# A change to a kernel

A Trainium2 kernel in raw Bass. Each change is traced through the code before it is run; then its result is given, and at the end why.

## The inputs

From the reference program:

~~~python
D_MODEL = 1024
BATCH = 1
SEQ = 256
DEPTH = 1
MEM_LEN = 256
MEM_HEADS = 4
MEM_HEAD_DIM = D_MODEL // MEM_HEADS
A_HEADS = 8
A_HEAD_DIM = 64
A_WIDTH = A_HEADS * A_HEAD_DIM
MOBA_BLOCK = 256
MOBA_TOPK = 3
B_HEADS = 4
B_QK_DIM = 64
B_V_DIM = 2 * B_QK_DIM
B_QK_WIDTH = B_HEADS * 2 * B_QK_DIM
B_WIDTH = B_HEADS * B_V_DIM
MIX_WIDTH = A_WIDTH + B_WIDTH
IN_WIDTH = 3 * A_WIDTH + 2 * B_QK_WIDTH + B_WIDTH
IN_SPLITS = [A_WIDTH, 2 * A_WIDTH, 3 * A_WIDTH, 3 * A_WIDTH + B_QK_WIDTH, 3 * A_WIDTH + 2 * B_QK_WIDTH]
N_ATT_HEADS = A_HEADS + B_HEADS
REL_BUCKETS = 32
REL_MAX_DIST = 128
D_FF = -(-8 * D_MODEL // (3 * 256)) * 256
Q_BLOCK = 128
EPS = 1e-6
NEG_INF = -1e30
DEPTH_2 = 2
N_A = DEPTH_2 // 2
N_B = DEPTH_2 - N_A
N_MEM = 256
HEAD_DIM = 64
RWKV_HEADS = 12
RWKV_DIM = RWKV_HEADS * HEAD_DIM
MEM_DIM = MEM_HEADS * HEAD_DIM
MIX_WIDTH_2 = RWKV_DIM + MEM_DIM
DECAY_LORA = 64
AAA_LORA = 64
MV_LORA = 32
GATE_LORA = 128
A_IN = RWKV_IN + MEM_DIM
MLA_HEADS = 12
def setup_inputs(seed=0):
    out = dict(first_inputs(seed))
    for name, value in second_inputs(seed + 1).items():
        if name != "x":
            out[name + "_2"] = value
    return out
def setup_inputs(seed=0):
    import zlib
    import numpy as np
    out = dict(_drawn_inputs(seed))
    spreads = {}
    factors = {'moba_out_g': 3.377,
     'diff_subln_g': 3.821,
     'cross_norm_g': 8.0,
     'mem_norm_g': 8.0,
     'ffn_norm_g': 3.448,
     'mem_norm_g_2': 8.0,
     'a_norm1_g_2': 2.951,
     'a_aaa_bias_2': 3.092,
     'a_lnx_g_2': 6.161,
     'a_lnx_b_2': 4.619,
     'a_norm2_g_2': 3.496,
     'kv_norm_g_2': 8.0,
     'kv_latent_g_2': 8.0,
     'b_norm1_g_2': 8.0,
     'b_q_norm_g_2': 8.0,
     'b_norm2_g_2': 4.796,
     'final_norm_g_2': 2.857}
    for name, (base, spread) in spreads.items():
        noise = np.random.default_rng([zlib.crc32(name.encode()), seed]).standard_normal(out[name].shape)
        drawn = base * np.exp(spread * noise) if base else spread * noise
        out[name] = __import__('jax').numpy.asarray(drawn.astype(out[name].dtype))
    for name, factor in factors.items():
        out[name] = (out[name] * factor).astype(out[name].dtype)
    return out
~~~

## The kernel

This version passes the check below. Parts that the changes do not touch are left out, as marked.

~~~python
import math
import numpy as np
import concourse.bass as bass
from concourse import mybir
F32 = mybir.dt.float32
F32R = mybir.dt.float32r
I32 = mybir.dt.int32
ACT = mybir.ActivationFunctionType
ALU = mybir.AluOpType
AX = mybir.AxisListType
P = 128
S = 256
NT = S // P
# ... lines 14 to 21 left out
RING = 4
# ... lines 23 to 26 left out
RWB = RW // P
C = 64
NC = S // C
# ... lines 30 to 35 left out
class Signal:
    def __init__(self, nc, name, step=1, **stages):
        self.sem, self.step = nc.alloc_semaphore(name), step
        self.first, self.count, at = {}, stages, 0
        for stage, n in stages.items():
            self.first[stage] = at
            at += n
    def at(self, stage, n):
        assert 0 <= n < self.count[stage], (stage, n)
        return self.sem, self.step * (self.first[stage] + n + 1)
    def all(self, stage):
        return self.at(stage, self.count[stage] - 1)
# ... lines 48 to 50 left out
    def at(self, chain, n):
        return self.chains[chain].at("all", n)
    def all(self, chain):
        return self.chains[chain].all("all")
    def of(self, chain):
        return self.chains[chain].sem
class Steps:
    def __init__(self, nc, engine, name):
        self.engine, self.sem, self.n = engine, nc.alloc_semaphore(name), 0
    def mark(self, instruction):
        instruction.then_inc(self.sem, 1)
        self.n += 1
        return self.n
    def so_far(self):
        return self.sem, self.n
JOBS = {}
# ... lines 67 to 94 left out
RESIDUAL = {"out0": "cross", "out1": "cross", "co0": "ffn0", "co1": "ffn0", "aout0": "ffn1", "aout1": "ffn1",
            "bout0": "ffn2", "bout1": "ffn2", "ff0": "n1", "ff1": "kvb", "ff2": "last"}
SOURCE = {"out": "mixed", "co": "oc", "aout": "amix", "bout": "bmix"}
def schedule():
    units, of = [], {}
    for name, job in JOBS.items():
        of[name] = []
# ... lines 102 to 113 left out
            way_back(NPAIR - 1)
            continue
# ... lines 116 to 122 stand in the diff
    return units, of
GAINS = {n: (i, name, w) for i, (n, name, w) in enumerate((
# ... lines 125 to 130 left out
ATTENTIONS = {"a": (8, 1, True), "b": (4, 2, True), "c": (4, 1, False), "m0": (4, 1, False), "m1": (4, 1, False),
              "l": (12, 1, True)}
FULL = [(0, 0, 4), (1, 0, 4), (0, 4, 4), (1, 4, 4)]
TURNS = {"mix": FULL, "mem": FULL, "mixed": FULL, "mem2": FULL, "oc": FULL, "lat": [(0, 0, 2), (1, 0, 2)],
         "qlat": [(0, 0, 4), (1, 0, 4)], "bmix": FULL}
SPLITS = {"cross": 1, "ffn0": 1, "n1": 1, "ffn1": 1, "kvb": 2, "ffn2": 1}
class Kernel:
    def __init__(self, nc, t, out_dram, total_units):
        self.nc, self.t, self.out_dram = nc, t, out_dram
        self.units, self.of = schedule()
        self.total_units = total_units
# ... lines 142 to 150 left out
        self.hi_done = nc.alloc_semaphore("weights_hi")
        self.lo_done = nc.alloc_semaphore("weights_lo")
        self.used = nc.alloc_semaphore("weights_used")
# ... lines 154 to 190 left out
        self.turned = Signal(nc, "blocks_turned", **turns)
        self.ch_hi = Signal(nc, "channels_hi", **turns)
        self.ch_lo = Signal(nc, "channels_lo", **turns)
        self.x_gained = Signal(nc, "channels_gained", mix=4, mem=4, mem2=4)
        self.x_kept = Signal(nc, "residual_kept", mix=4)
        rows = [n for n, j in JOBS.items() if len(j) == 5 and n not in RESIDUAL and n[:3] != "ain"]
# ... lines 197 to 200 left out
        self.blocks = Signal(nc, "channel_blocks_made", **{n: (3 if n[:2] == "ff" else 0 if n == "ain5" else 1)
                                                           for n in JOBS if n in RESIDUAL or n[:3] == "ain"})
# ... lines 203 to 211 left out
        self.ht_turned = Signal(nc, "heads_turned", qk_a=4, qk_b=4, ck=4, cq=4, mk0=1, mk1=1, v=4, m1=1, l=12)
# ... lines 213 to 224 left out
    def rw_signals(self):
# ... lines 226 to 230 left out
        self.pool_once = Signal(nc, "pool_made", ident=1, half=1, ones=2, blocks=1, raw0=1, sig0=1, reset=1, causal=1, k_rot=2)
# ... lines 232 to 242 left out
        self.xt_v = ChainSignal(nc, "inverse_ts_added", both)
        self.x_v = ChainSignal(nc, "inverses_turned", both)
        self.kb_p = Signal(nc, "key_rows_turned", chunk=2 * (NC - 1))
        self.kb_a = Signal(nc, "key_rows_kept", chunk=2 * (NC - 1))
        self.rhs_p = ChainSignal(nc, "rhs_made", NC)
        self.rhs_a = ChainSignal(nc, "rhs_kept", NC)
        self.av_p = Signal(nc, "rhs_of_values_made", chunk=2 * (NC - 1))
        self.u_p = ChainSignal(nc, "u_made", NC)
        self.u_a = ChainSignal(nc, "u_kept", NC)
# ... lines 252 to 267 stand in the diff
    def sb(self, name, shape, dtype=F32):
        return self.nc.alloc_sbuf_tensor(name, shape, dtype)
# ... lines 270 to 273 left out
    def memory(self):
# ... lines 275 to 278 left out
        self.w_lo = nc.alloc_sbuf_tensor_at("w_lo", [P, RING, UNIT], F32R, offset=ring_at)
        self.w_hi = self.sb("w_hi", [P, RING, UNIT], F32R)
        self.x, self.xn = self.sb("x", [P, KT, S]), self.sb("xn", [P, NT, D])
        at = nc.sbuf_base + (-nc.sbuf_base) % 64
# ... lines 283 to 285 left out
        self.XG = nc.alloc_sbuf_tensor_at("x_channels_gained", [P, KT, S], F32, offset=at + 4 * KT * S)
# ... lines 287 to 294 left out
        self.cols = self.sb("cols", [P, 64])
# ... lines 296 to 300 left out
        self.same_head, self.centring = self.sb("same_head", [P, P]), self.sb("centring", [P, P])
        self.lnx_eps, self.unit = self.sb("lnx_eps", [P, 1]), self.sb("unit", [P, C])
# ... lines 303 to 313 left out
        self.bank = [nc.alloc_psum_tensor(f"bank{b}", [P, 512], F32)[:, :] for b in range(8)]
# ... lines 315 to 318 left out
        self.line, self.bias = work("bias_lines", 16, [P, NH, RL]), work("bias", 64, [P, NH, 384])
# ... lines 320 to 328 left out
        self.OC = {n: (work(f"{n}_channels_hi", kb, [P, KT, S], F32R), work(f"{n}_channels_lo", kb + 8, [P, KT, S], F32R))
                   for n, kb in (("mixed", 64), ("oc", 8), ("bmix", 8))}
# ... lines 331 to 342 left out
        self.gates, self.values = work("gates", 54, [P, 2, 2, S]), work("values", 58, [P, 2, 2, S])
# ... lines 344 to 347 left out
        self.sh, self.qmT = work("shifted", 48, [P, SHB, S]), work("memory_queries", 94, [P, 2, S])
        self.kk, self.lr = work("removal_key", 68, [P, RWB, S]), work("learning_rate", 74, [P, RWB, S])
# ... lines 350 to 354 left out
        self.ar, self.bk = work("a_and_r", 24, [P, RWB, NC, 2 * C]), work("b_and_k", 36, [P, RWB, NC, 2 * C])
        self.gate, self.gated = work("gate", 8, [P, RWB, S]), in_channels("gate_and_gain", 6.125, [P, RWB, S])
        self.rest = self.xn[:, :, 0:RW].rearrange("p t (j s) -> p j t s", s=S)
        self.vu = work("v_and_u", 84.5, [P, NC, RW])
# ... lines 359 to 364 left out
        self.rhs, self.state = work("rhs", 44, [P, 2, RWB, C]), work("state", 80, [P, NC, RWB, C])
        self.ys = [self.gains[0][:, 0:RWB * C], self.gains[0][:, RWB * C:2 * RWB * C]]
        self.ys += [x[:, :, :].rearrange("p b t -> p (b t)") for x in self.xi]
        self.ysq = [self.gains[1][:, 0:RWB * C], self.gains[1][:, RWB * C:2 * RWB * C]]
# ... lines 369 to 379 left out
        _, _, c0, width, _ = JOBS[name]
# ... lines 381 to 391 left out
    def turn_bank(self, stage, n):
        return (0, 1)[n % 2] if stage == "mem" else 4 + n
    def gain_cols(self, name, b=None):
        c0 = CHANNEL_GAINS[name][0]
        return self.gcols[:, c0:c0 + KT] if b is None else self.gcols[:, c0 + b:c0 + b + 1]
# ... lines 397 to 403 left out
        if stage in ROW_NORMS:
# ... lines 405 to 408 left out
    def product_block(self, name, m):
        return self.product_bank(name, m // 2)[:, (m % 2) * S:(m % 2 + 1) * S]
# ... lines 411 to 414 left out
        n, step, bias = ATTENTIONS[tag]
# ... lines 416 to 439 left out
        at, w = {"a": (0, 64), "b": (512, P), "c": (0, 256), "l": (0, 64)}.get(tag, (RW, 64))
# ... lines 441 to 444 left out
        n, step, _, _, total, _ = self.attention(tag)
# ... lines 446 to 452 left out
        if stage in ("qk_a", "qk_b"):
            return 4 + n % 2
        return {"mk0": 4, "mk1": 5, "m1": 6}.get(stage, 4 + n % 6 % 4)
    def scale_of(self, tag):
# ... lines 457 to 462 stand in the diff
for _n, _w in (("a_shift_mu_2", SHB * P), ("a_decay_bias_2", RW), ("a_aaa_bias_2", RW), ("a_k_k_2", RW), ("a_k_a_2", RW),
# ... lines 464 to 466 left out
def recurrence_order():
    order = []
    for level in range(1, LEVELS + 1):
        order += [("first", 0, level), ("first", 1, level)]
# ... lines 471 to 488 stand in the diff
        return nc.tensor.matmul(out, lhs, rhs, start=start, stop=stop)
    def warm(n, b):
        for _ in range(n):
            nc.tensor.transpose(bank[b][:, 0:P], ident, ident)
    def turns(stage, groups, *after):
        for sem, value in after:
# ... lines 495 to 504 left out
    def turned_ready(stage, tok, kk, low):
        n = next(n for n, g in enumerate(TURNS[stage]) if g[0] == tok and g[1] <= kk < g[1] + g[2])
        if (stage, n, low) not in known:
            known.add((stage, n, low))
            PE.wait_ge(*(k.ch_lo if low else k.ch_hi).at(stage, n))
    def split_ready(stage, part, kk, low):
        if (stage, part, kk, low) not in known:
            known.add((stage, part, kk, low))
            PE.wait_ge(*(k.x_lo if low else k.x_hi).at(stage, KT * part + kk))
    PASSES = ((0, k.w_hi), (0, k.w_lo), (1, k.w_hi))
    def product(name, i, x, turned=None, split=None):
        u, k0, n = k.of[name][i]
        _, _, _, _, _, width, pitch = k.units[u]
        banks, first, final = JOBS[name][4], i == 0, i == len(k.of[name]) - 1
        s, segs = u % RING, [(c, min(512, width - c)) for c in range(0, width, 512)]
        PE.wait_ge(k.lo_done, u + 1)
        for tok in range(NT):
            for p_, (low, w) in enumerate(PASSES):
                for kk in range(n):
                    if turned is not None:
                        turned_ready(turned, tok, k0 + kk, low)
                    if split is not None:
                        split_ready(split[0], split[1], k0 + kk, low)
                    for c, cw in segs:
                        m = matmul(bank[banks[tok * len(segs) + c // 512]][:, 0:cw], x[low][:, k0 + kk, tok * P:(tok + 1) * P],
                                   w[:, s, kk * pitch + c:kk * pitch + c + cw], first and p_ == 0 and kk == 0,
# ... lines 531 to 536 stand in the diff
            product(name, i, x, turned, split)
    def channel_block(out, u, cols, k0, n, pitch, x, start, stop, turned=None, split=None):
        s = u % RING
        for p_, (low, w) in enumerate(PASSES):
# ... lines 541 to 549 left out
    def channel_product(name, i, x, turned=None, split=None):
        u, k0, n = k.of[name][i]
        _, _, _, _, _, width, pitch = k.units[u]
        first, final, tiles = i == 0, i == len(k.of[name]) - 1, width // P
        PE.wait_ge(k.lo_done, u + 1)
        for m_ in range(tiles):
# ... lines 556 to 560 left out
    def channel_job(name, x, turned=None, split=None):
        for i in range(len(k.of[name])):
            channel_product(name, i, x, turned, split)
# ... lines 564 to 579 left out
    def heads_turned(stage, blocks, banks=(4, 5, 6, 7), freed=()):
        for n in range(0, len(blocks), 4):
            b = bank[banks[n // 4 % len(banks)]]
            for sem, value in freed[n // 4] if n // 4 < len(freed) else ():
                PE.wait_ge(sem, value)
            for j, (src, rows) in enumerate(blocks[n:n + 4]):
                m = nc.tensor.transpose(b[0:rows, j * P:(j + 1) * P], src, ident)
            m.then_inc(k.ht_turned.sem, 1)
    def column_blocks(src, c0, n):
        return [(src[:, tok, c0 + b * P:c0 + (b + 1) * P], P) for b in range(n) for tok in range(NT)]
    def attention(tag, between=None, after=0):
        n, step, spans, off, total, dv = k.attention(tag)
        bias = ATTENTIONS[tag][2]
# ... lines 593 to 627 left out
        state = {"n": 0}
# ... lines 629 to 640 left out
    X, M, L, Q = (k.XH, k.XL), (k.MH, k.ML), (k.LH, k.LL), (k.QH, k.QL)
    PE.wait_ge(*k.pool_once.at("ident", 0))
    warm(18, 4)
# ... lines 644 to 650 stand in the diff
        b = bank[2 + h % 6]
# ... lines 652 to 674 left out
    beside = ["in3", "in4", "in5", "ck0", "ck1", "cv0", "cv1"]
    unit = one_unit(beside, {n: X if n[0] == "i" else M for n in beside}, "in2", {"ck0": "mem"})
# ... lines 677 to 726 left out
    unit = one_unit(["kv_m0", "kv_m1"], {"kv_m0": M, "kv_m1": M}, None, {"kv_m0": "mem2"})
# ... lines 728 to 743 left out
        name, stage = f"ff{n}", f"ffn{n}"
# ... lines 745 to 783 left out
    for g in range(6):
        if g >= 2:
            PE.wait_ge(*k.raw_made.at("ain", 2 * (g - 2) + 1))
        for i in range(len(k.of[f"ain{g}"])):
            channel_product(f"ain{g}", i, X, split=("n1", 0))
            if (g, i) == (0, 1):
# ... lines 790 to 801 stand in the diff
    mean_squares("kvb")
    product("kvd", 1, (k.KH, k.KL), split=("kvb", 0))
    job("bin0", X, split=("kvb", 1))
# ... lines 805 to 850 left out
    for b in range(KT):
        PE.wait_ge(*k.ch_squares.at("last", b))
        for tok in range(NT):
# ... lines 854 to 857 left out
        PE.wait_ge(*k.last_gained.at("last", b))
        for tok in range(NT):
# ... lines 860 to 866 stand in the diff
    PE.wait_ge(*k.r_kept.all("n1"))
# ... lines 868 to 902 left out
    attention("m0")
    PE.wait_ge(*k.exped.all("m0"))
# ... lines 905 to 913 stand in the diff
               True).then_inc(k.pe_once.sem, 1)
# ... lines 915 to 928 left out
    for piece, n, level in recurrence_order():
# ... lines 930 to 938 left out
        elif piece == "second":
# ... lines 940 to 942 left out
            for j in range(6):
                for e in range(2):
                    side = removal_side(e)
                    mm = matmul(bank[2 * q + 1][side, j * C:(j + 1) * C], k.w[q][side, j, :], k.xt[side, m, h0 + j, :], j == 0, j == 5)
            mm.then_inc(k.xt_p.of(f"q{q}"), 1)
        elif piece == "keys":
            PE.wait_ge(*(k.kb_a.at("chunk", 2 * n - 1) if n else k.g_v.all("heads")))
            for j, blocks in enumerate(((0, 1, 2, 3), (4, 5))):
# ... lines 951 to 971 stand in the diff
                    for b in range(RWB):
                        r0 = 64 * q
                        mm = matmul(bank[4 + q][out_rows, b * C:(b + 1) * C], ar[r0:r0 + 64, b, n, 0:C], k.state[r0:r0 + 64, n, b, :],
                                    False, b == RWB - 1)
                    mm.then_inc(k.rhs_p.of(f"q{q}"), 1)
        elif piece == "u":
            rows = removal_side(n)
# ... lines 979 to 987 left out
        elif piece == "state":
# ... lines 989 to 991 left out
            for q in range(2):
                PE.wait_ge(*k.u_a.at(f"q{q}", n))
            for b in range(RWB):
                for q in range(2):
                    h = 2 * b + q
# ... lines 997 to 1047 stand in the diff
            V.tensor_tensor(k.w_lo[:, s, :], k.w_raw[:, s, :], k.w_hi[:, s, :].bitcast(F32), ALU.subtract).then_inc(k.lo_done, 1)
            split["n"] += 1
    def norm_rows(stage, rows, width):
        V.wait_ge(*k.gain_loaded({"qlat": "q"}.get(stage, stage)))
        for tok in range(NT):
# ... lines 1053 to 1056 left out
    def channels_lo(stage, turns):
        hi, low = k.turn_target(stage)
        for n in turns:
            tok, k0, m = TURNS[stage][n]
            cols = (slice(None), slice(k0, k0 + m), slice(tok * P, (tok + 1) * P))
# ... lines 1062 to 1077 stand in the diff
        lo(u + AHEAD)
    def rows_of(name):
        _, _, _, width, banks = JOBS[name]
# ... lines 1081 to 1096 left out
        hi, low = k.split_target(stage, part)
# ... lines 1098 to 1130 left out
    def attention(tag, between=None, finish=None):
# ... lines 1132 to 1159 left out
        for i in range(n + 2 + (finish is not None)):
            if i < n:
                for h in range(i * step, (i + 1) * step):
# ... lines 1163 to 1175 left out
                    else:
                        L = b[:, 0:total]
# ... lines 1178 to 1202 left out
    def one_unit(names, rows):
        flat, state = [(name, i) for name in names for i in range(len(k.of[name]))], {"n": 0}
        def go():
# ... lines 1206 to 1210 left out
            if i == len(k.of[name]) - 1:
                rows(name)
        return go
    V.memset(k.tab[:, :], NEG).then_inc(k.dve_once.sem, 1)
# ... lines 1215 to 1221 stand in the diff
    for h in range(0, NH, 2):
        V.wait_ge(*k.bias_made.at("heads", h))
# ... lines 1224 to 1330 left out
    for g in range(6):
# ... lines 1332 to 1343 left out
            V.wait_ge(*k.x_lo.all("n1"))
# ... lines 1345 to 1351 stand in the diff
    V.wait_ge(*k.dve.so_far())
    k.dve.mark(V.tensor_tensor(angle, k.posf[:, :].unsqueeze(2).to_broadcast((P, NT, 16)),
                               k.freq[:, :].unsqueeze(1).to_broadcast((P, NT, 16)), ALU.mult))
# ... lines 1355 to 1425 left out
def raw_channels(k, g, R):
    V, name = k.nc.vector, f"ain{g}"
    for n, b0 in enumerate(range(4 * g, min(4 * g + 4, 22), 2)):
# ... lines 1429 to 1438 left out
        V.wait_ge(*k.pool_once.at("raw0", 0))
        k.dve.mark(V.tensor_tensor(k.sh[:, b0:b0 + 2, :], k.raw[:, b0:b0 + 2, 0:S], k.raw[:, b0:b0 + 2, 1:S + 1], ALU.subtract))
        V.wait_ge(*k.dve.so_far())
# ... lines 1442 to 1448 stand in the diff
    def columns(name):
        return k.cols[:, COL_OF[name]:COL_OF[name] + RWB]
    V.wait_ge(*k.dve_once.at("shift", 2 * RWB - 1))
    V.tensor_tensor(kk[:, :, :], kB, columns("a_k_k_2").unsqueeze(2).to_broadcast((P, RWB, S)), ALU.mult).then_inc(k.dve_once.sem, 1)
# ... lines 1453 to 1558 left out
    for piece, n, level in recurrence_order():
# ... lines 1560 to 1589 left out
        elif piece == "state":
# ... lines 1591 to 1621 stand in the diff
        V.wait_ge(*k.rhs_p.at("q1", n))
        V.tensor_copy(k.rhs[removal_side(n), 1, :, :], made).then_inc(k.rhs_a.of("q1"), 1)
    else:
        V.wait_ge(*k.u_p.at("q1", n))
        V.tensor_copy(solutions(k, n, 1), made).then_inc(k.u_a.of("q1"), 1)
def solutions(k, n, q):
# ... lines 1628 to 1636 stand in the diff
            if u >= RING:
                A.wait_ge(k.used, u - RING + 1)
            A.activation(k.w_hi[:, s, :], k.w_raw[:, s, :], ACT.Copy).then_inc(k.hi_done, 1)
            split["n"] += 1
    def squares(stage, rows, width, junk=None):
        for tok in range(NT):
            A.activation((k.xn if junk is None else junk)[:, tok, 0:width], rows[:, tok, 0:width], ACT.Square,
                         scale=float(width) ** -0.5, accum_out=k.rstd_cols(stage)[:, tok:tok + 1]).then_inc(k.squares.sem, 1)
    def channels_hi(stage, turns):
        high, _ = k.turn_target(stage)
        for n in turns:
            tok, k0, m = TURNS[stage][n]
            A.wait_ge(*k.turned.at(stage, n))
# ... lines 1650 to 1658 stand in the diff
    def product(name, i):
        u = k.of[name][i][0]
        hi(u + 1)
        hi(u + AHEAD)
    def rows_of(name):
        _, _, _, width, banks = JOBS[name]
        per, norm = -(-width // 512), k.job_norm(name)
# ... lines 1666 to 1697 left out
    def attention(tag, between=None, finish=None):
        n, step, spans, off, total, dv = k.attention(tag)
        bias = ATTENTIONS[tag][2]
        for i in range(n + 2 + (finish is not None)):
            if i < n:
                for h in range(i * step, (i + 1) * step):
                    L = k.lbuf[:, h % 2, 0:total] if bias else bank[4 + h % 2][:, 0:total]
# ... lines 1705 to 1731 left out
    def one_unit(names, rows):
        flat, state = [(name, i) for name in names for i in range(len(k.of[name]))], {"n": 0}
        def go():
# ... lines 1735 to 1739 left out
            if i == len(k.of[name]) - 1:
                rows(name)
        return go
    nc.scalar.dma_start(k.gain_rows[0:KT, :], k.t["mix_norm_g"].rearrange("a (n p) -> (a n) p", p=P)).then_inc(k.io_mix, 16)
# ... lines 1744 to 1754 stand in the diff
    A.wait_ge(k.io_x, 16)
    squares("mix", k.xn, D, k.mem_squares)
# ... lines 1757 to 1844 left out
    for b in range(KT):
        A.activation(k.sq["n1_2"][:, b, :], k.x[:, b, :], ACT.Square, scale=k.gain_cols("final", b)).then_inc(k.ch_squares.sem, 1)
    for g in range(6):
        for i in range(len(k.of[f"ain{g}"])):
# ... lines 1849 to 1855 stand in the diff
    A.wait_ge(*k.dve_once.at("half", 0))
# ... lines 1857 to 1894 left out
    for b in range(KT):
        A.wait_ge(*k.added.at("last", b // 2))
        A.activation(k.sq["last"][:, b, :], k.x[:, b, :], ACT.Square).then_inc(k.ch_squares.sem, 1)
        A.activation(k.xg[:, b, :], k.x[:, b, :], ACT.Copy, scale=k.gain_cols("last", b)).then_inc(k.last_gained.sem, 1)
    A.wait_ge(*k.rstd_done.all("last"))
    for half in range(2):
# ... lines 1901 to 1907 stand in the diff
    A.wait_ge(*k.dve_once.at("shift", 19))
    A.activation(sh[:, 19, :], sh[:, 19, :], ACT.Sigmoid).then_inc(k.act_once.sem, 1)
    A.wait_ge(*k.pool_once.at("sig0", 0))
    for b in range(RWB):
        A.wait_ge(*k.pe_once.at("up", b))
        A.activation(k.sig[:, b, :, 1:C + 1], bank[4 + b % 2][:, 0:S].rearrange("p (c t) -> p c t", c=NC), ACT.Sigmoid,
                     bias=k.col("a_decay_bias_2", b)).then_inc(k.act_once.sem, 1)
# ... lines 1915 to 1947 left out
    for piece, n, level in recurrence_order():
# ... lines 1949 to 1952 left out
        elif piece == "rhs":
            side = removal_side(n)
            for q in range(2 if n < 2 else 1):
                A.wait_ge(*k.rhs_p.at(f"q{q}", n))
                A.activation(k.rhs[side, q, :, :], bank[4 + q][side, 0:RWB * C].rearrange("p (b v) -> p b v", b=RWB),
                             ACT.Copy).then_inc(k.rhs_a.of(f"q{q}"), 1)
        elif piece == "u":
            for q in range(2 if n < 2 else 1):
# ... lines 1961 to 1986 stand in the diff
        nc.gpsimd.dma_start(k.gain_of(name), t[GAINS[name][1]].to_broadcast((P, GAINS[name][2]))).then_inc(k.io_gain[GAINS[name][0] % 2], 16)
# ... lines 1988 to 2210 left out
~~~

## The check

Each version is built for the chip and then run in the instruction-level simulator with its race detector on. The run must end, and the outputs must be finite and agree with the reference within bounds. A version can fail by a data race, a semaphore race, a deadlock, NaN or inf, wrong values, a read of memory that it has not written, or a refusal by the build. The simulator fills memory that was never written with NaN and refuses most reads of bytes that still belong to an earlier tile. The race detector takes semaphore waits and drains, with what follows from them, as order. Queue order serves between TensorE's matmuls and transposes, except in the row-tile case below; on another engine it does not order a compute instruction's write after an earlier compute instruction's read, whatever the distance. It also counts as data races, when nothing orders them, two engines on one PSUM bank and 32-partition quadrant, reads included; two matmuls from different row tiles of one tiling mode into one bank and quadrant; and two Pool instructions in which different Q7 cores both read or both write the same 16 partitions, the cores being counted from each operand's start partition. A wait on an engine's compute instruction covers its earlier compute instructions. Most reads of SBUF or PSUM bytes last written under another tensor's name are refused, padding included.

## Change 1, to the kernel above

~~~diff
--- before.py
+++ after.py
@@ -116,7 +116,7 @@
         w, nk, c0, width, _ = job
         pitch = 256 if (width <= 256 and nk == KT) else 512 if width <= 512 else width
         per = min(nk, UNIT // pitch)
-        for k in range(0, nk, per):
+        for k in (range(nk - per, -1, -per) if name[:4] == "aout" else range(0, nk, per)):
             n = min(per, nk - k)
             of[name].append((len(units), k, n))
             units.append(("part", w, k, n, c0, width, pitch))
@@ -252,16 +252,14 @@
         self.st_p = Signal(nc, "states_made", chunk=NC - 1)
         self.st_v = Signal(nc, "states_kept", chunk=NC - 1)
         self.y_p = Signal(nc, "y_made", chunk=NC)
-        self.y_a = Signal(nc, "y_kept", chunk=NC)
-        self.cen_p = Signal(nc, "y_centred", chunk=NC)
         self.sq_a = Signal(nc, "y_squares", chunk=NC)
         self.var_p = Signal(nc, "y_variances", chunk=NC)
         self.ln_a = Signal(nc, "y_logs", chunk=NC)
         self.rs_a = Signal(nc, "y_inverse_deviations", chunk=NC)
         self.t_v = Signal(nc, "y_gated", chunk=NC)
-        self.o_v = Signal(nc, "y_out", chunk=NC)
-        self.o_hi = Signal(nc, "y_out_hi", chunk=NC)
-        self.o_lo = Signal(nc, "y_out_lo", chunk=NC)
+        self.o_v = Signal(nc, "y_out", chunk=NC + 1)
+        self.o_hi = Signal(nc, "y_out_hi", chunk=NC + 1)
+        self.o_lo = Signal(nc, "y_out_lo", chunk=NC + 1)
         self.m_p = Signal(nc, "memory_out_turned", one=1)
         self.m_hi = Signal(nc, "memory_out_hi", one=1)
         self.m_lo = Signal(nc, "memory_out_lo", one=1)
@@ -457,6 +455,7 @@
         return {"c": 0.0625, "l": float(QK) ** -0.5}.get(tag, 0.125)
     def col(self, name, b):
         return self.cols[:, COL_OF[name] + b:COL_OF[name] + b + 1]
+Y_BANK, VARIANCE_BANK = (7, 7, 7, 6), (7, 7, 2, 3)
 ROW_NORMS = ("mix", "mem", "moba", "mem2", "lat", "qlat")
 CH_NORMS = ("cross", "ffn0", "n1", "ffn1", "kvb", "ffn2", "last")
 COL_OF, ROWS_LOADED = {}, 0
@@ -471,18 +470,22 @@
         order += [("keys", level - 2, 0)] if 2 <= level < NC + 1 else [("batch", 2, 0)] if level == 1 else []
         order += [("second", 0, level), ("second", 1, level)]
         order += [("batch", 3, 0)] if level == 1 else [("rest", level - 2, 0)] if level < 4 else []
-    beside = [("rhs", 0), ("u", 0), ("state", 0), ("rhs", 1), ("u", 1), ("y", 0), ("state", 1), ("y", 1), ("memory", 0), ("rhs", 2)]
+    beside = [[("rhs", 0)], [("u", 0)], [("state", 0), ("unit", 0)], [("values", 1), ("rhs", 1)], [("u", 1), ("unit", 1)],
+              [("before", 0), ("y", 0)], [("state", 1), ("variance", 0)], [("before", 1), ("y", 1), ("unit", 2)],
+              [("values", 2), ("rhs", 2)], [("variance", 1), ("unit", 3)]]
     for level in range(1, LEVELS + 1):
-        order += [("first", 2, level), ("first", 3, level), beside.pop(0) + (0,)]
-        order += [("second", 2, level), ("second", 3, level), beside.pop(0) + (0,)]
-    order += [(piece, c, 0) for piece, c in (("u", 2), ("centre", 0), ("state", 2), ("variance", 0), ("rhs", 3), ("y", 2), ("centre", 1),
-                                             ("u", 3), ("variance", 1), ("y", 3), ("centre", 2), ("centre", 3),
-                                             ("variance", 2), ("variance", 3))]
+        order += [("first", 2, level), ("first", 3, level)] + [(piece, n, 0) for piece, n in beside.pop(0)]
+        order += [("second", 2, level), ("second", 3, level)] + [(piece, n, 0) for piece, n in beside.pop(0)]
+    order += [(piece, n, 0) for piece, n in (
+        ("u", 2), ("memory", 0), ("state", 2), ("scale", 0), ("values", 3), ("rhs", 3), ("before", 2), ("scale", 1), ("u", 3), ("y", 2),
+        ("before", 3), ("y", 3), ("variance", 2), ("way", 0), ("variance", 3), ("way", 1), ("scale", 2), ("scale", 3))]
     return order
 def key_side(c):
     return slice(C * (c % 2), C * (c % 2) + C)
 def removal_side(c):
     return key_side(c + 1)
+def out_parts(c):
+    return [(c, 0, RWB)] if c < NC - 1 else [(c, 4, RWB), (c + 1, 0, 4)]
 def tensor_program(k):
     nc, PE, bank, ident = k.nc, k.nc.tensor, k.bank, k.ident[:, :]
     def matmul(out, lhs, rhs, start, stop):
@@ -531,6 +534,18 @@
                                    final and p_ == 2 and kk == n - 1)
             if final and tok == 0:
                 m.then_inc(k.tok0.sem, 1)
+        m.then_inc(k.used, 1)
+    def first_product(x):
+        banks = JOBS["in0"][4]
+        PE.wait_ge(k.hi_done, 1)
+        for p_, (low, w) in enumerate(((0, k.w_hi), (1, k.w_hi), (0, k.w_lo))):
+            if p_ == 2:
+                PE.wait_ge(k.lo_done, 1)
+            for tok in range(NT):
+                for kk in range(4):
+                    turned_ready("mix", tok, kk, low)
+                    m = matmul(bank[banks[tok]][:, :], x[low][:, kk, tok * P:(tok + 1) * P], w[:, 0, kk * 512:(kk + 1) * 512],
+                               p_ == kk == 0, False)
         m.then_inc(k.used, 1)
     def job(name, x, turned=None, split=None):
         for i in range(len(k.of[name])):
@@ -644,7 +659,7 @@
     PE.wait_ge(k.io_mix, 16)
     nc.tensor.transpose(bank[3][:, 0:KT], k.gain_rows[0:KT, :], k.ident[0:KT, 0:KT]).then_inc(k.pe_once.sem, 1)
     turns("mix", (0, 1, 2, 3), (k.io_x, 16))
-    product("in0", 0, X, "mix")
+    first_product(X)
     PE.wait_ge(*k.act_once.all("table"))
     PE.wait_ge(*k.dve_once.at("table", 0))
     for h in range(NH):
@@ -790,12 +805,25 @@
                 mean_squares("n1")
             if (g, i) == (1, 0):
                 broadcast("n1")
-    recurrence_tensor(k, matmul, heads_turned, attention)
-    warm(30, 4)
-    PE.wait_ge(*k.o_hi.all("chunk"))
-    PE.wait_ge(*k.o_lo.all("chunk"))
-    channel_job("aout0", k.OC["amix"])
-    channel_job("aout1", k.OC["amix"])
+    def way_part(name, i, tiles, kks, start, final=False, ready=None):
+        u, k0, _ = k.of[name][i]
+        s, x = u % RING, k.OC["amix"]
+        PE.wait_ge(k.lo_done, u + 1)
+        for m_ in tiles:
+            for p_, (low, w) in enumerate(PASSES):
+                if ready is not None and m_ == 0 and p_ != 1:
+                    PE.wait_ge(*(k.o_lo if low else k.o_hi).at("chunk", ready))
+                for kk in kks:
+                    m = matmul(k.product_block(name, m_), w[:, s, kk * 512 + m_ * P:kk * 512 + (m_ + 1) * P], x[low][:, k0 + kk, :],
+                               start and p_ == 0 and kk == kks[0] and m_ % 2 == 0, final and p_ == 2 and kk == kks[-1] and m_ % 2 == 1)
+            if final and m_ == 1:
+                m.then_inc(k.blocks.sem, 1)
+        return m
+    recurrence_tensor(k, matmul, heads_turned, attention, way_part)
+    for g in range(2):
+        name = f"aout{g}"
+        way_part(name, 0, range(4), (0, 1), False, ready=None if g else NC - 1).then_inc(k.used, 1)
+        way_part(name, 1, range(4), (0, 1, 2, 3), False, True, None if g else NC).then_inc(k.used, 1)
     feed_forward(1)
     PE.wait_ge(*k.up_scaled.all("ff1"))
     product("kvd", 0, (k.KH, k.KL), split=("kvb", 0))
@@ -860,7 +888,7 @@
             m = nc.tensor.transpose(bank[2 * tok + b // 4][:, b % 4 * P:(b % 4 + 1) * P], k.xg[:, b, tok * P:(tok + 1) * P], ident)
         if b % 4 == 3:
             m.then_inc(k.last_turned.sem, 1)
-def recurrence_tensor(k, matmul, heads_turned, attention):
+def recurrence_tensor(k, matmul, heads_turned, attention, way_part):
     nc, PE, bank, ident = k.nc, k.nc.tensor, k.bank, k.ident[:, :]
     sh, ar, bk = k.sh, k.ar, k.bk
     PE.wait_ge(k.io_lora, 64)
@@ -905,9 +933,13 @@
     PE.wait_ge(*k.pt.all("m0"))
     PE.wait_ge(*k.dve_once.at("shift", 17))
     PE.wait_ge(*k.o.all("m0"))
+    PE.wait_ge(*k.pool_once.at("blocks", 0))
     for tok in range(NT):
-        heads_turned("v", [(sh[:, 2 * RWB + b, tok * P:(tok + 1) * P], P) for b in range(RWB)], (4 + 2 * tok, 5 + 2 * tok))
-    PE.wait_ge(*k.pool_once.at("blocks", 0))
+        for j, blocks in enumerate(((0, 1, 2, 3), (4, 5))):
+            for i, b in enumerate(blocks):
+                m = matmul(bank[4 + 2 * tok + j][:, i * P:(i + 1) * P], sh[:, 2 * RWB + b, tok * P:(tok + 1) * P], k.centring[:, :],
+                           i == 0, i == len(blocks) - 1)
+            m.then_inc(k.ht_turned.sem, 1)
     PE.wait_ge(*k.dve_once.at("rk", 0))
     for n in range(3):
         matmul(bank[n][:, :].rearrange("p (k t) -> p k t", k=2), k.same_head[:, :], k.rk[:, 2 * n:2 * n + 2, :], True,
@@ -951,21 +983,21 @@
                 for i, b in enumerate(blocks):
                     mm = nc.tensor.transpose(bank[4 + j][:, i * P:(i + 1) * P], bk[:, b, n, :], ident)
                 mm.then_inc(k.kb_p.sem, 1)
-        elif piece == "rhs":
-            rows, out_rows = key_side(n), removal_side(n)
-            if n == 0:
-                PE.wait_ge(*k.kb_a.all("chunk"))
+        elif piece in ("values", "rhs"):
+            rows, out_rows, last = key_side(n), removal_side(n), n % 2
+            if piece == "values" or n == 0:
+                if n == 0:
+                    PE.wait_ge(*k.kb_a.all("chunk"))
+                else:
+                    for q in range(2):
+                        PE.wait_ge(*k.u_a.at(f"q{q}", n - 1))
+                for q in (1 - last, last):
+                    for b in range(RWB):
+                        h = 2 * b + q
+                        mm = matmul(bank[4 + q][out_rows, b * C:(b + 1) * C], k.g[h][rows, n, 0:C], k.vu[rows, n, h * C:(h + 1) * C],
+                                    b == 0, n == 0 and b == RWB - 1)
+                    mm.then_inc(k.av_p.sem if n else k.rhs_p.of(f"q{q}"), 1)
             else:
-                for q in range(2):
-                    PE.wait_ge(*k.u_a.at(f"q{q}", n - 1))
-            last = n % 2
-            for q in (1 - last, last):
-                for b in range(RWB):
-                    h = 2 * b + q
-                    mm = matmul(bank[4 + q][out_rows, b * C:(b + 1) * C], k.g[h][rows, n, 0:C], k.vu[rows, n, h * C:(h + 1) * C],
-                                b == 0, n == 0 and b == RWB - 1)
-                mm.then_inc(k.av_p.sem if n else k.rhs_p.of(f"q{q}"), 1)
-            if n:
                 PE.wait_ge(*k.av_p.at("chunk", 2 * n - 1))
                 PE.wait_ge(*k.st_v.at("chunk", n - 1))
                 for q in (1 - last, last):
@@ -997,51 +1029,56 @@
                     mm = matmul(bank[6][64 * q:64 * q + 64, b * C:(b + 1) * C], k.kb[n][:, h * C:(h + 1) * C],
                                 k.vu[:, n, h * C:(h + 1) * C], n == 0 and b == 0, b == RWB - 1)
             mm.then_inc(k.st_p.sem, 1)
-        elif piece == "y":
-            PE.wait_ge(*(k.y_a.at("chunk", n - 1) if n else k.kb_a.all("chunk")))
-            if n == 2:
+        elif piece == "before":
+            if n == 0:
+                PE.wait_ge(*k.kb_a.all("chunk"))
+            elif n == 1:
+                PE.wait_ge(*k.ln_a.at("chunk", 0))
+            elif n == 2:
                 PE.wait_ge(*k.m_hi.all("one"))
                 PE.wait_ge(*k.m_lo.all("one"))
+            if n:
+                PE.wait_ge(*k.st_v.at("chunk", n - 1))
+                for q in range(2):
+                    for b in range(RWB):
+                        r0 = 64 * q
+                        matmul(bank[Y_BANK[n]][r0:r0 + 64, b * C:(b + 1) * C], k.state[r0:r0 + 64, n, b, :], ar[r0:r0 + 64, b, n, C:2 * C],
+                               b == 0, False)
+        elif piece == "y":
             for q in range(2):
                 PE.wait_ge(*k.u_a.at(f"q{q}", n))
             for q in range(2):
                 for b in range(RWB):
-                    h, o = 2 * b + q, bank[7][64 * q:64 * q + 64, b * C:(b + 1) * C]
-                    mm = matmul(o, k.vu[:, n, h * C:(h + 1) * C], k.g[h][:, n, C:2 * C], b == 0, n == 0 and b == RWB - 1)
-            if n:
-                for q in range(2):
-                    for b in range(RWB):
-                        r0 = 64 * q
-                        mm = matmul(bank[7][r0:r0 + 64, b * C:(b + 1) * C], k.state[r0:r0 + 64, n, b, :], ar[r0:r0 + 64, b, n, C:2 * C],
-                                    False, b == RWB - 1)
+                    h, o = 2 * b + q, bank[Y_BANK[n]][64 * q:64 * q + 64, b * C:(b + 1) * C]
+                    mm = matmul(o, k.vu[:, n, h * C:(h + 1) * C], k.g[h][:, n, C:2 * C], n == 0 and b == 0, b == RWB - 1)
             mm.then_inc(k.y_p.sem, 1)
         elif piece == "memory":
-            PE.wait_ge(*k.y_a.at("chunk", 1))
+            PE.wait_ge(*k.ln_a.at("chunk", 1))
             for j in range(2):
                 for tok in range(NT):
                     mm = nc.tensor.transpose(bank[7][:, (2 * j + tok) * P:(2 * j + tok + 1) * P], k.xn[:, tok, RW + j * P:RW + (j + 1) * P],
                                              ident)
             mm.then_inc(k.m_p.sem, 1)
-        elif piece == "centre":
-            PE.wait_ge(*k.y_a.at("chunk", n))
-            if n == 0:
-                for q in range(2):
-                    PE.wait_ge(*k.xt_v.all(f"q{q}"))
-            if n >= 2:
-                PE.wait_ge(*k.t_v.at("chunk", n - 2))
-            matmul(bank[2 * (n % 2)][:, 0:RWB * C], k.centring[:, :], k.ys[n], True,
-                   True).then_inc(k.cen_p.sem, 1)
         elif piece == "variance":
             PE.wait_ge(*k.sq_a.at("chunk", n))
-            if n >= 2:
-                PE.wait_ge(*k.ln_a.at("chunk", n - 2))
-            matmul(bank[2 * (n % 2) + 1][:, 0:RWB * C], k.same_head[:, :], k.ysq[n % 2], True,
+            if n < 2:
+                PE.wait_ge(*k.t_v.at("chunk", n))
+            matmul(bank[VARIANCE_BANK[n]][:, 0:RWB * C], k.same_head[:, :], k.ysq[n % 2], True,
                    True).then_inc(k.var_p.sem, 1)
+        elif piece == "way":
+            if n == 0:
+                PE.wait_ge(*k.xt_v.all("q0"))
+                PE.wait_ge(*k.xt_v.all("q1"))
+                way_part("aout0", 0, (0,), (2, 3), True)
+            else:
+                way_part("aout0", 0, (1, 2, 3), (2, 3), True)
+                PE.wait_ge(*k.ln_a.at("chunk", 3))
+                way_part("aout1", 0, range(4), (2, 3), True)
 def vector_program(k):
     nc, V, bank = k.nc, k.nc.vector, k.bank
-    split = {"n": 0}
+    split = {"n": 0, "end": k.of["aout0"][0][0]}
     def lo(n):
-        while split["n"] < min(n, k.total_units):
+        while split["n"] < min(n, split["end"]):
             u = split["n"]
             s = u % RING
             V.wait_ge(k.hi_done, u + 1)
@@ -1062,16 +1099,22 @@
             V.wait_ge(*k.ch_hi.at(stage, n))
             V.tensor_tensor(low[cols], bank[k.turn_bank(stage, n)][:, 0:m * P].rearrange("p (k t) -> p k t", k=m),
                             hi[cols].bitcast(F32), ALU.subtract).then_inc(k.ch_lo.sem, 1)
-    def gained_split(stage, gained):
+    def gained(stage, n, rows):
+        tok, k0, m = TURNS[stage][n]
+        V.wait_ge(*k.turned.at(stage, n))
+        V.tensor_tensor(rows[:, k0:k0 + m, tok * P:(tok + 1) * P],
+                        bank[k.turn_bank(stage, n)][:, 0:m * P].rearrange("p (k t) -> p k t", k=m),
+                        k.gain_cols(stage)[:, k0:k0 + m].unsqueeze(2).to_broadcast((P, m, P)), ALU.mult).then_inc(k.x_gained.sem, 1)
+    def gained_lo(stage, n, rows):
         hi, low = k.turn_target(stage)
-        for n, (tok, k0, m) in enumerate(TURNS[stage]):
-            cols = (slice(None), slice(k0, k0 + m), slice(tok * P, (tok + 1) * P))
-            V.wait_ge(*k.turned.at(stage, n))
-            V.tensor_tensor(gained[cols], bank[k.turn_bank(stage, n)][:, 0:m * P].rearrange("p (k t) -> p k t", k=m),
-                            k.gain_cols(stage)[:, k0:k0 + m].unsqueeze(2).to_broadcast((P, m, P)),
-                            ALU.mult).then_inc(k.x_gained.sem, 1)
-            V.wait_ge(*k.ch_hi.at(stage, n))
-            V.tensor_tensor(low[cols], gained[cols], hi[cols].bitcast(F32), ALU.subtract).then_inc(k.ch_lo.sem, 1)
+        tok, k0, m = TURNS[stage][n]
+        cols = (slice(None), slice(k0, k0 + m), slice(tok * P, (tok + 1) * P))
+        V.wait_ge(*k.ch_hi.at(stage, n))
+        V.tensor_tensor(low[cols], rows[cols], hi[cols].bitcast(F32), ALU.subtract).then_inc(k.ch_lo.sem, 1)
+    def gained_split(stage, rows):
+        for n in range(len(TURNS[stage])):
+            gained(stage, n, rows)
+            gained_lo(stage, n, rows)
     def product(name, i):
         u = k.of[name][i][0]
         lo(u + 1)
@@ -1215,7 +1258,13 @@
     V.wait_ge(*k.pe_once.at("mixcols", 0))
     V.tensor_copy(k.gcols[:, 0:KT], bank[3][:, 0:KT]).then_inc(k.dve_once.sem, 1)
     V.wait_ge(*k.dve_once.at("mixcols", 0))
-    gained_split("mix", k.XG)
+    for n in range(4):
+        gained("mix", n, k.XG)
+    for n in range(2):
+        gained_lo("mix", n, k.XG)
+    lo(1)
+    for n in range(2, 4):
+        gained_lo("mix", n, k.XG)
     V.wait_ge(*k.act_once.at("table", 0))
     V.tensor_tensor(k.tab_lo[:, :], k.tab[:, :], k.tab_hi[:, :].bitcast(F32), ALU.subtract).then_inc(k.dve_once.sem, 1)
     product("in0", 0)
@@ -1345,7 +1394,8 @@
         for b in range(2 * (g - 2), 2 * (g - 1)) if g >= 2 else ():
             V.scalar_tensor_tensor(out=k.x[:, b, :], in0=k.x[:, b, :], scalar=k.gain_cols("final", b), in1=k.R[:, 0, :], op0=ALU.mult,
                                    op1=ALU.mult).then_inc(k.x1.sem, 1)
-    recurrence_vector(k, attention)
+    split["end"] = k.total_units
+    recurrence_vector(k, attention, lo)
     rope, red = k.rope, k.rope[:, 2, :, :]
     angle, around = rope[:, 0, :, :], rope[:, 1, :, :]
     k.dve.mark(V.tensor_copy(k.posf[:, :], k.posi[:, :]))
@@ -1442,7 +1492,7 @@
         for b in (b0, b0 + 1):
             V.scalar_tensor_tensor(out=k.sh[:, b, :], in0=k.sh[:, b, :], scalar=k.col("a_shift_mu_2", b),
                                    in1=k.raw[:, b, 1:S + 1], op0=ALU.mult, op1=ALU.add).then_inc(k.dve_once.sem, 1)
-def recurrence_vector(k, attention):
+def recurrence_vector(k, attention, lo):
     nc, V, bank, sh = k.nc, k.nc.vector, k.bank, k.sh
     rB, kB = sh[:, 0:RWB, :], sh[:, RWB:2 * RWB, :]
     kk, lr, cs, ar = k.kk, k.lr, k.cs, k.ar
@@ -1591,31 +1641,36 @@
             V.wait_ge(*k.st_p.at("chunk", n))
             V.tensor_tensor(k.state[:, n + 1, :, :], bank[6][:, 0:RWB * C].rearrange("p (b v) -> p b v", b=RWB),
                             k.state_factor[:, :, n:n + 1].to_broadcast((P, RWB, C)), ALU.mult).then_inc(k.st_v.sem, 1)
+        elif piece == "unit":
+            lo(k.of["aout0"][0][0] + n + 1)
         elif piece in ("rhs", "u") and n >= 2:
             kept_by_dve(k, piece, n)
         elif piece == "memory":
             V.wait_ge(*k.m_hi.all("one"))
             low, hi = k.OC["amix"][1][:, RWB:KT, :], k.OC["amix"][0][:, RWB:KT, :]
             V.tensor_tensor(low, bank[7][:, :].rearrange("p (k t) -> p k t", k=2), hi.bitcast(F32), ALU.subtract).then_inc(k.m_lo.sem, 1)
-        elif piece == "centre":
+        elif piece == "y":
             V.wait_ge(*k.sq_a.at("chunk", n))
             V.wait_ge(*k.act_once.at("gated", 0))
-            ys = k.ys[n].rearrange("p (b t) -> p b t", b=RWB)
-            V.tensor_tensor(ys, bank[2 * (n % 2)][:, 0:RWB * C].rearrange("p (b t) -> p b t", b=RWB), k.gated[:, :, n * C:(n + 1) * C],
-                            ALU.mult).then_inc(k.t_v.sem, 1)
-        elif piece == "variance":
-            ys, rs = (x.rearrange("p (b t) -> p b t", b=RWB) for x in (k.ys[n], k.ysq[n % 2]))
+            V.tensor_tensor(k.ys[n].rearrange("p (b t) -> p b t", b=RWB), bank[Y_BANK[n]][:, 0:RWB * C].rearrange("p (b t) -> p b t", b=RWB),
+                            k.gated[:, :, n * C:(n + 1) * C], ALU.mult).then_inc(k.t_v.sem, 1)
+        elif piece == "scale":
             V.wait_ge(*k.rs_a.at("chunk", n))
             V.wait_ge(*k.t_v.at("chunk", n))
-            k.dve.mark(V.tensor_tensor(ys, ys, rs, ALU.mult))
             V.wait_ge(*k.dve_once.all("rest"))
-            V.wait_ge(*k.dve.so_far())
             tokens = slice(n * C, (n + 1) * C)
-            V.tensor_tensor(k.ys[n].rearrange("p (j s t) -> p j s t", s=2, t=C), k.ys[n].rearrange("p (j s t) -> p j s t", s=2, t=C),
-                            rest[:, :, :, tokens], ALU.add).then_inc(k.o_v.sem, 1)
-            V.wait_ge(*k.o_hi.at("chunk", n))
-            V.tensor_tensor(k.OC["amix"][1][:, 0:RWB, tokens], ys, k.OC["amix"][0][:, 0:RWB, tokens].bitcast(F32),
-                            ALU.subtract).then_inc(k.o_lo.sem, 1)
+            for part, b0, b1 in out_parts(n):
+                ys, rs = (x[:, b0 * C:b1 * C] for x in (k.ys[n], k.ysq[n % 2]))
+                k.dve.mark(V.tensor_tensor(ys, ys, rs, ALU.mult))
+                V.wait_ge(*k.dve.so_far())
+                ys = ys.rearrange("p (j s t) -> p j s t", s=2, t=C)
+                V.tensor_tensor(ys, ys, rest[:, b0 // 2:b1 // 2, :, tokens], ALU.add).then_inc(k.o_v.sem, 1)
+            for m in ((), (2, 3))[n - 2] if n >= 2 else (n,):
+                tokens = slice(m * C, (m + 1) * C)
+                for part, b0, b1 in out_parts(m):
+                    V.wait_ge(*k.o_hi.at("chunk", part))
+                    V.tensor_tensor(k.OC["amix"][1][:, b0:b1, tokens], k.ys[m][:, b0 * C:b1 * C].rearrange("p (b t) -> p b t", t=C),
+                                    k.OC["amix"][0][:, b0:b1, tokens].bitcast(F32), ALU.subtract).then_inc(k.o_lo.sem, 1)
 def kept_by_dve(k, piece, n):
     V, made = k.nc.vector, k.bank[5][removal_side(n), 0:RWB * C].rearrange("p (b v) -> p b v", b=RWB)
     if piece == "rhs":
@@ -1628,9 +1683,9 @@
     return k.vu[removal_side(n), n, :].rearrange("p (b q v) -> p b q v", q=2, v=C)[:, :, q, :]
 def scalar_program(k):
     nc, A, bank = k.nc, k.nc.scalar, k.bank
-    split = {"n": 0}
+    split = {"n": 0, "end": k.of["aout0"][0][0]}
     def hi(n):
-        while split["n"] < min(n, k.total_units):
+        while split["n"] < min(n, split["end"]):
             u = split["n"]
             s = u % RING
             A.wait_ge(k.loaded[s], 16 * (u // RING + 1))
@@ -1650,9 +1705,10 @@
             A.activation(high[:, k0:k0 + m, tok * P:(tok + 1) * P],
                          bank[k.turn_bank(stage, n)][:, 0:m * P].rearrange("p (k t) -> p k t", k=m),
                          ACT.Copy).then_inc(k.ch_hi.sem, 1)
-    def gained_hi(stage, gained):
+    def gained_hi(stage, gained, groups=(0, 1, 2, 3)):
         high, _ = k.turn_target(stage)
-        for n, (tok, k0, m) in enumerate(TURNS[stage]):
+        for n in groups:
+            tok, k0, m = TURNS[stage][n]
             cols = (slice(None), slice(k0, k0 + m), slice(tok * P, (tok + 1) * P))
             A.wait_ge(*k.x_gained.at(stage, n))
             A.activation(high[cols], gained[cols], ACT.Copy).then_inc(k.ch_hi.sem, 1)
@@ -1744,11 +1800,12 @@
     A.wait_ge(*k.dve_once.at("neg", 0))
     nc.scalar.dma_start(k.tab[0:NB - 1, :], k.t["rel_bias_table"]).then_inc(k.io_table, 16)
     nc.scalar.dma_start(k.hot[:, :], k.t["bucket_one_hot"]).then_inc(k.io_table, 16)
-    gained_hi("mix", k.XG)
+    gained_hi("mix", k.XG, (0, 1))
+    hi(1)
+    gained_hi("mix", k.XG, (2, 3))
     A.wait_ge(k.io_table, 32)
     A.activation(k.tab_hi[:, :], k.tab[:, :], ACT.Copy).then_inc(k.act_once.sem, 1)
     A.activation(k.hot_r[:, :], k.hot[:, :], ACT.Copy).then_inc(k.act_once.sem, 1)
-    hi(1)
     for n, (tok, k0, m) in enumerate(TURNS["mix"]):
         A.activation(k.x[:, k0:k0 + m, tok * P:(tok + 1) * P], bank[4 + n][:, :].rearrange("p (k t) -> p k t", k=m),
                      ACT.Copy).then_inc(k.x_kept.sem, 1)
@@ -1849,7 +1906,8 @@
             product(f"ain{g}", i)
         if g == 1:
             broadcast("n1")
-    recurrence_scalar(k, attention)
+    split["end"] = k.total_units
+    recurrence_scalar(k, attention, hi)
     A.wait_ge(*k.dve_once.at("angle", 0))
     A.activation(k.sinr[:, :, :], k.rope[:, 2, :, :], ACT.Sin).then_inc(k.act_once.sem, 1)
     A.activation(k.rope[:, 3, :, :], k.rope[:, 2, :, :], ACT.Abs).then_inc(k.act_once.sem, 1)
@@ -1901,7 +1959,7 @@
         A.wait_ge(*k.last_turned.at("last", half))
         A.activation(k.xn[:, 1, 512 * half:512 * half + 512], bank[2 + half][:, :], ACT.Copy,
                      scale=k.rstd_cols("last")[:, 1:2]).then_inc(k.last_rows_a.sem, 1)
-def recurrence_scalar(k, attention):
+def recurrence_scalar(k, attention, hi):
     A, bank, sh = k.nc.scalar, k.bank, k.sh
     A.wait_ge(*k.dve_once.at("shift", 18))
     A.activation(sh[0:64, 18, :], sh[0:64, 18, :], ACT.Tanh).then_inc(k.act_once.sem, 1)
@@ -1961,26 +2019,31 @@
                 A.wait_ge(*k.u_p.at(f"q{q}", n))
                 A.activation(solutions(k, n, q), bank[4 + q][removal_side(n), 0:RWB * C].rearrange("p (b v) -> p b v", b=RWB),
                              ACT.Copy).then_inc(k.u_a.of(f"q{q}"), 1)
+        elif piece == "unit":
+            hi(k.of["aout0"][0][0] + n + 1)
         elif piece == "y":
             A.wait_ge(*k.y_p.at("chunk", n))
-            A.activation(k.ys[n], bank[7][:, 0:RWB * C], ACT.Copy).then_inc(k.y_a.sem, 1)
+            if n >= 2:
+                A.wait_ge(*k.o_v.at("chunk", n - 2))
+            A.activation(k.ysq[n % 2], bank[Y_BANK[n]][:, 0:RWB * C], ACT.Square, scale=0.125).then_inc(k.sq_a.sem, 1)
         elif piece == "memory":
             A.wait_ge(*k.m_p.all("one"))
             A.activation(k.OC["amix"][0][:, RWB:KT, :], bank[7][:, :].rearrange("p (k t) -> p k t", k=2), ACT.Copy).then_inc(k.m_hi.sem, 1)
-        elif piece == "centre":
-            A.wait_ge(*k.cen_p.at("chunk", n))
-            if n >= 2:
-                A.wait_ge(*k.o_v.at("chunk", n - 2))
-            A.activation(k.ysq[n % 2], bank[2 * (n % 2)][:, 0:RWB * C], ACT.Square, scale=0.125).then_inc(k.sq_a.sem, 1)
         elif piece == "variance":
             A.wait_ge(*k.var_p.at("chunk", n))
+            A.activation(k.ysq[n % 2], bank[VARIANCE_BANK[n]][:, 0:RWB * C], ACT.Ln, bias=k.lnx_eps[:, 0:1]).then_inc(k.ln_a.sem, 1)
+        elif piece == "scale":
             rs = k.ysq[n % 2]
-            A.activation(rs, bank[2 * (n % 2) + 1][:, 0:RWB * C], ACT.Ln, bias=k.lnx_eps[:, 0:1]).then_inc(k.ln_a.sem, 1)
             A.wait_ge(*k.ln_a.at("chunk", n))
             A.activation(rs, rs, ACT.Exp, scale=-0.5).then_inc(k.rs_a.sem, 1)
-            A.wait_ge(*k.o_v.at("chunk", n))
-            A.activation(k.OC["amix"][0][:, 0:RWB, n * C:(n + 1) * C], k.ys[n].rearrange("p (b t) -> p b t", b=RWB),
-                         ACT.Copy).then_inc(k.o_hi.sem, 1)
+            for m in ((), (2, 3))[n - 2] if n >= 2 else (n,):
+                scaled_hi(k, m)
+def scaled_hi(k, n):
+    A = k.nc.scalar
+    for part, b0, b1 in out_parts(n):
+        A.wait_ge(*k.o_v.at("chunk", part))
+        A.activation(k.OC["amix"][0][:, b0:b1, n * C:(n + 1) * C], k.ys[n][:, b0 * C:b1 * C].rearrange("p (b t) -> p b t", t=C),
+                     ACT.Copy).then_inc(k.o_hi.sem, 1)
 def gpsimd_program(k):
     nc, G, t = k.nc, k.nc.gpsimd, k.t
     def load_gain(name):
~~~

### Trace

1. Hunks in order.
- Schedule: `aout*` units are listed from high k to low.
- Signals: `y_a` and `cen_p` go, and `o_v`, `o_hi`, `o_lo` count NC+1 = 5.
- `Y_BANK = (7,7,7,6)` and `VARIANCE_BANK = (7,7,2,3)` appear.
- The recurrence order gains `unit`, `values`, `before`, `scale`, `way` and loses `centre`. `out_parts` is new.
- `first_product` replaces `product("in0", 0, ...)`.
- `way_part` replaces the `aout` channel jobs.
- The v transposes become matmuls with `k.centring`.
- `rhs` and `y` are each split in two, and `memory` waits on `ln_a`.
- DVE and ACT: `split["end"]`, the mix split reordered, `unit` conversions in the loop, gating at `y`, scaling at `scale`.

2. Schedule. Width 512 gives pitch 512. `first_product` reads four 512-wide blocks from a unit, which agrees with 4 per unit, so with nk = 8 `range(4, -1, -4)` gives k = 4, 0. Unit 0 of `aout0` holds blocks 4..7 and unit 1 holds 0..3. `way_part` reads `x[low][:, k0 + kk, :]`, so kk 2,3 of unit 0 are blocks 6,7, the memory blocks, and kk 0,1 are 4,5. Every block is summed once per pass.

3. Does the pop count match? The old `beside` had ten entries popped two per level, so LEVELS = 5. The new list has ten lists. They close evenly.

4. `first_product`. PE waits `hi_done` 1, runs x_hi·w_hi and x_lo·w_hi, then waits `lo_done` 1 for x_hi·w_lo. The start flag `p_ == kk == 0` is true once per token bank. ACT does groups 0,1, then `hi(1)`, then groups 2,3. DVE does gained 0..3, lo 0,1, `lo(1)`, lo 2,3. Only turns 0 and 1 are needed for kk 0..3, so there is no cycle. `gained_lo` reads XG after `ch_hi`, which ACT raised after waiting on `x_gained`, and that orders DVE's own write. ACT's later `x_kept` reads still follow `x_gained` 3.

5. Centring of v. The output is sh.T @ centring, the centred values as token rows, provided the matrix is symmetric. u, state and y are linear in the value columns, so centring carries through to y. The four `ht_turned` increments remain (two tokens, two banks), and the banks are still 4+2tok and 5+2tok. Start is on i == 0 only, with blocks in disjoint columns, an idiom that the Trainium skill's PSUM page gives. Is the matrix ready? PE now waits `pool_once.at("blocks", 0)` before this use. Where centring is written is left out; nothing printed shows a later writer. The writer of `rest` is left out too; its channel layout is that of `sh`, not of `vu`.

6. `values`/`rhs`. For n = 1: `values` waits `u_a(q,0)`, starts banks 4 and 5 on rows `removal_side(1)`, and increments `av_p` twice. `rhs` waits `av_p.at(1)`, the completed K-row matmuls, so the other row tile does not overlap. It also waits `st_v(0)`, raised by DVE at `("state",0)`, earlier in the order. At n = 3, `av_p.at(5)` is the last of six.

7. Bank 7.
- y0: `before` 0 has only its wait, and `y` starts with n == 0 and b == 0. ACT squares after `y_p`; DVE multiplies after `sq_a`, so the two reads do not meet.
- Variance 0 writes bank 7 after `sq_a(0)` and `t_v(0)`. ACT Ln reads it, and `before` 1 waits `ln_a(0)`.
- Chunk 1 follows the same path. `memory` waits `ln_a(1)`; variance 1 sits in the last beside list, ahead of it.
- `before` 2 waits `m_hi` and `m_lo`.
No open pair remains.

8. Does y accumulate on stale bits? For n ≥ 1, `before` starts on b == 0 for each 64-row half, and its later blocks overwrite cleared columns. `y` then adds with start False. Between `before` 2 and `y` 2 nothing else uses bank 7. The two halves lie in different quadrants, so their K-row tiles do not share a bank quadrant. Bank 6 for chunk 3: `before` 3 waits `st_v(2)`, the last of three state reads.

9. Bank 2 for variance 2: the `xt_v` waits now stand in `way`, after it. Variance 2 waits `sq_a(2)`, hence `y_p(2)`, hence u of chunk 2. That u needs the finished inverses, whose last products went through banks 2q and 2q+1. The wait lines of `u` are left out, but without them u would already race. Bank 3 for variance 3 stands behind u of chunk 3 likewise.

10. `ysq` reuse. ACT `y` 2 waits `o_v(0)`, issued by DVE in `scale` 0, earlier on DVE's list. `o_v(0)` follows the rs read. `y` 3 waits `o_v(1)` from `scale` 1. Ln writes `ysq` after `var_p`, so PE has read it. Exp waits `ln_a`. In `ys`, DVE's multiply is covered by `t_v` and the addition by `dve.so_far()`. The new DVE writes to the gain and `xi` buffers stand behind `sq_a`, which reaches back through the u chain to earlier engine work.

11. Parts. Chunk 3 yields (3,4,6) and (4,0,4). The slice 4C:6C rearranges to [P,1,2,64], matching `rest[:, 2:3, :, tokens]`; 0:4C gives [P,2,2,64]. Increments run 0,1,2,3,4 on `o_v`, `o_hi` and `o_lo`. At `scale` 2 the tuple is (), and at `scale` 3 it is (2,3). ACT there waits o_v 2,3,4; DVE raises all three before it waits on `o_hi`. No cycle.

12. `way`. `aout0` m 0 starts its bank. m 1 then runs with start False into bits that start cleared, and m 2 starts the next bank. PE reads the memory blocks after the m waits of `before` 2. `aout1` starts after `ln_a(3)`. The banks of both jobs are left out. The waits fit 0,1 and 2,3. Final parts: `ready` 3 covers blocks 4,5 of all chunks and `ready` 4 the rest, for hi and lo. `blocks` gets one increment per job, and `used` gets four in unit order.

13. Conversions. Before the loop, `end` stops at aout0's first unit u0. `unit` 0..3 converts u0..u0+3, exactly four ring slots, whose former units belong to finished `ain` products. PE waits `lo_done` before reading, and all four are converted before `way` in both lists. The loader's reload waits are left out; a later load on that queue held behind delayed `lo_done` could matter, but nothing printed shows one.

14. Remaining: does DVE's wait on `gated`, now at `y` 0, hold? ACT's line for it is left out; it would hang only if made after ACT's `y` 0. `dve_once.all("rest")` is waited in `scale`, after the `rest` pieces of levels 2 and 3.

15. Weighing: no fault follows from the printed lines. The riskiest new access is variance 0 written into bank 7, closed by `PE.wait_ge(*k.t_v.at("chunk", n))` with `sq_a`. Next is the early use of centring, which rests on the `blocks` wait. The forecast is that the version passes, with residual doubt in the hidden bank tables, loader and `gated` placement.

Verdict before the run: it passes the check (chance of passing: 77 in 100).

### Result

The version passed the check. It also gave the right result on a Trainium2 chip.

## Why change 1 passed

A near version deadlocked:

~~~text
DeadlockException: Deadlock detected!
simulate(): machine quiescent with 53 timeline(s) still parked — deadlock:
  core 0 I-10821: parked on SemWait { wait: SyncWait { sync_type: semaphore, id: 211, ant_name: Some("y_out_hi"), wait_mode: sem_ge_imm, wait_value: Some(3), wait_reg: None }, receive_overhead_ns: 7 }
  core 0 I-12426: parked on SemWait { wait: SyncWait { sync_type: semaphore, id: 210, ant_name: Some("y_out"), wait_mode: sem_ge_imm, wait_value: Some(4), wait_reg: None }, receive_overhead_ns: 8 }
[cut]
~~~

From that version to this one:

~~~diff
--- before.py
+++ after.py
@@ -1666,8 +1666,10 @@
                 ys = ys.rearrange("p (j s t) -> p j s t", s=2, t=C)
                 V.tensor_tensor(ys, ys, rest[:, b0 // 2:b1 // 2, :, tokens], ALU.add).then_inc(k.o_v.sem, 1)
-            for part, b0, b1 in out_parts(n):
-                V.wait_ge(*k.o_hi.at("chunk", part))
-                V.tensor_tensor(k.OC["amix"][1][:, b0:b1, tokens], k.ys[n][:, b0 * C:b1 * C].rearrange("p (b t) -> p b t", t=C),
-                                k.OC["amix"][0][:, b0:b1, tokens].bitcast(F32), ALU.subtract).then_inc(k.o_lo.sem, 1)
+            for m in ((), (2, 3))[n - 2] if n >= 2 else (n,):
+                tokens = slice(m * C, (m + 1) * C)
+                for part, b0, b1 in out_parts(m):
+                    V.wait_ge(*k.o_hi.at("chunk", part))
+                    V.tensor_tensor(k.OC["amix"][1][:, b0:b1, tokens], k.ys[m][:, b0 * C:b1 * C].rearrange("p (b t) -> p b t", t=C),
+                                    k.OC["amix"][0][:, b0:b1, tokens].bitcast(F32), ALU.subtract).then_inc(k.o_lo.sem, 1)
 def kept_by_dve(k, piece, n):
     V, made = k.nc.vector, k.bank[5][removal_side(n), 0:RWB * C].rearrange("p (b v) -> p b v", b=RWB)
@@ -2035,8 +2037,6 @@
             A.wait_ge(*k.ln_a.at("chunk", n))
             A.activation(rs, rs, ACT.Exp, scale=-0.5).then_inc(k.rs_a.sem, 1)
-            if n != 2:
-                scaled_hi(k, n)
-            if n == 3:
-                scaled_hi(k, 2)
+            for m in ((), (2, 3))[n - 2] if n >= 2 else (n,):
+                scaled_hi(k, m)
 def scaled_hi(k, n):
     A = k.nc.scalar
~~~

The easiest place to break was the last scaling pass, where DVE and ACT wait on each other. DVE raises `o_v` and then waits `o_hi`; ACT waits `o_v` and then raises `o_hi`.

In the near version DVE, in `scale` 2, waits `k.o_hi.at("chunk", part)` with part 2, a value of 3. ACT skips chunk 2 there (`if n != 2`) and in `scale` 3 calls `scaled_hi(k, 3)` first, which waits `o_v` part 3, a value of 4. DVE raises that only in its own `scale` 3, behind its parked wait. The message shows both waits: `y_out_hi` at 3 and `y_out` at 4. It names no engines, so the pairing comes from the code.

Now both engines use `for m in ((), (2, 3))[n - 2] if n >= 2 else (n,)`. In `scale` 2 neither touches `o_hi`. In `scale` 3 DVE raises `o_v` to 4 and 5 before its first `o_hi` wait, so ACT can serve chunks 2 and 3 in order.

The common order also keeps the counts meaningful: 3 is chunk 2, 4 is blocks 4 and 5 of chunk 3, 5 is its blocks 0 to 3. PE's `ready` values NC - 1 and NC wait for 4 and 5. The deciding rule comes from code and message: a count reaches its value only if the instruction raising it does not stand behind a wait that is never met.

The trace in hindsight. The forecast was right. Step 11 decided it: it found the tuple empty at `scale` 2 and (2, 3) at `scale` 3, with DVE raising its three `o_v` parts before any `o_hi` wait. Steps 5, 9, 12, 13 and 14 rested in part on left-out lines: the writer of centring and of `rest`, the waits of `u`, the bank tables of both `aout` jobs, the loader and the place of `gated`. For this kernel the pass settles in the simulator that none of these gives a race, a hang or values out of bounds; the separate chip run gave the right result.

To carry over. When one engine's work on a chunk is put off to a later piece and another engine waits on it, walk both queues piece by piece with the semaphore values, and check that both take the chunks in the same order, since a counting wait names only how many increments came.
